# Two-layer transformer trunk: gated FFNs around three-branch mixing, 256 tokens

A Trainium2 kernel in Tile, and a series of changes to it. Each change is traced through the code, then its result is given.

The kernel runs two layers, each a gated FFN, a mixing block with three branches, and a second FFN, on 256 tokens of width 1024. Weights arrive by `nc.sync` DMA into `raw` tiles; ScalarE and VectorE split most of them into `hi` and `lo`, and TensorE forms each product of split operands with three matmuls into PSUM. In the FFN one or more 1024-wide gate/up column groups use `Seven`, a Winograd scheme of seven block products over sums of token blocks (`sh`, `sl`) and sums of weight blocks (`t1`, `t2`, `b12`). Tile derives all ordering from the order of accesses in the code, and each tag has a fixed slot count: `raw` 5, `hi` and `lo` 3 each, `s8` 7, `y` 3, `acc` 4. At the start, each slice of the first six weight tiles pops one entry of `opening` while any is left, which interleaves the `u.first` loads and the loads of `h` with the weight stream.

## The inputs

The reference program's inputs, by name, type and shape:

~~~text
x: float32 [1, 256, 1024]
positions: int32 [1, 256]
ffn1_norm: float32 [2, 1024]
ffn1_w_gate: float32 [2, 1024, 2816]
ffn1_w_up: float32 [2, 1024, 2816]
ffn1_w_down: float32 [2, 2816, 1024]
mix_norm: float32 [2, 1024]
w_in: float32 [2, 1024, 5536]
mla_q_norm: float32 [2, 256]
mla_w_uq: float32 [2, 256, 768]
mla_kv_norm: float32 [2, 128]
mla_w_ukv: float32 [2, 128, 1024]
diff_lambda_q1: float32 [2, 32]
diff_lambda_k1: float32 [2, 32]
diff_lambda_q2: float32 [2, 32]
diff_lambda_k2: float32 [2, 32]
diff_subln: float32 [2, 64]
pool_w: float32 [2, 4, 128, 128]
pool_b: float32 [2, 4, 128]
pool_scale: float32 [2, 512]
w_branch: float32 [2, 3, 512, 1024]
w_out: float32 [2, 1024, 1024]
ffn2_norm: float32 [2, 1024]
ffn2_w_gate: float32 [2, 1024, 2816]
ffn2_w_up: float32 [2, 1024, 2816]
ffn2_w_down: float32 [2, 2816, 1024]
final_norm: float32 [1024]
~~~

## The kernel

This version passes the check below. Parts that the changes do not touch are left out, as marked.

~~~python
import math
from contextlib import ExitStack
import numpy as np
import concourse.bass as bass
import concourse.tile as tile
from concourse import mybir
from concourse.masks import make_identity
from concourse._compat import with_exitstack
F32 = mybir.dt.float32
F32R = mybir.dt.float32r
I32 = mybir.dt.int32
BF16 = mybir.dt.bfloat16
AF = mybir.ActivationFunctionType
ALU = mybir.AluOpType
AX = mybir.AxisListType
P = 128
D = 1024
S = 256
DEPTH = 2
DFF = 2816
EPS = 1e-6
KD = D // P
KF = DFF // P
NH = 8
ROPE_HALF = 16
MLA_SCALE = 96.0 ** -0.5
DIFF_SCALE = 32.0 ** -0.5
NEG = -1e30
def sevens(layer, pre):
    return (2048,) if (layer, pre) == (0, "ffn1") else (1536,)
C_CQ, C_DQ, C_DK, C_DV, C_P, C_G = 0, 416, 928, 1440, 1952, 2464
SM_F1, SM_MX, SM_F2, SM_QN, SM_KVN, SM_SUB, SM_PB, SM_PS, SM_N = 0, 8, 16, 24, 26, 27, 28, 32, 36
SM_INV = SM_N * DEPTH
SM_RC = SM_INV + ROPE_HALF
SM_DS = SM_RC + 64
SM_SL = SM_DS + 4
SM_W = SM_SL + NH
def plan():
    tiles = []
    def add(name, layer, k, nk, c, nc_):
        tiles.append((name, layer, k, nk, c, nc_))
    def ffn(layer, pre):
        for c in range(0, 2 * DFF, 1024):
            blocks = range(c, min(c + 1024, 2 * DFF), 512)
            order = [(b, k) for k in (0, 4) for b in blocks] if c == 0 else [(b, k) for b in blocks for k in (0, 4)]
            if c // 2 in sevens(layer, pre):
                order = [(c, 0), (c + 512, 0), (c + 512, 4), (c, 4)]
            for b, k in order:
                add(f"{pre}_gu", layer, k, 4, b, 512)
        for half in range(2):
            for k in range(0, KF, 4):
                add(f"{pre}_w_down", layer, k, min(4, KF - k), half * 512, 512)
    for l in range(DEPTH):
        ffn(l, "ffn1")
        for c, n in ((C_CQ, 416), (C_P, 512), (C_DQ, 512)):
            for k in (0, 4):
# ... lines 57 to 73 left out
        ffn(l, "ffn2")
    return tiles
@with_exitstack
def trunk(ctx, tc, x, xt, positions, wall, small, lamrow, fnorm, out):
# ... lines 78 to 82 left out
    const = ctx.enter_context(tc.tile_pool(name="const", bufs=1))
    wp = ctx.enter_context(tc.tile_pool(name="wp", bufs=3))
    s8 = ctx.enter_context(tc.tile_pool(name="s8", bufs=1))
    tp = ctx.enter_context(tc.tile_pool(name="tp", bufs=2))
    sp = ctx.enter_context(tc.tile_pool(name="sp", bufs=4))
    pa = ctx.enter_context(tc.tile_pool(name="pa", bufs=4, space=bass.MemoryType.PSUM))
    pt = ctx.enter_context(tc.tile_pool(name="pt", bufs=3, space=bass.MemoryType.PSUM))
    po = ctx.enter_context(tc.tile_pool(name="po", bufs=1, space=bass.MemoryType.PSUM))
    def acc():
        return pa.tile([P, 512], F32, tag="acc", name="acc")
    def trp():
        return pt.tile([P, 512], F32, tag="tr", name="tr")
    def big(shape, dt, name):
        return s8.tile(shape, dt, tag="s8", name=name, bufs=7)
    def big2(shape, dt, name):
        return s8.tile(shape, dt, tag="y", name=name, bufs=3)
    h = const.tile([P, 2, D], F32, name="h")
    ident = const.tile([P, P], F32, name="ident")
    sm = const.tile([P, SM_W], F32, name="sm")
    mhalf = const.tile([P, 16], F32, name="mhalf")
    nc.scalar.dma_start(out=sm, in_=small)
    xT = s8.tile([P, KD, S], F32, tag="s8", name="xT", bufs=7)
    idle = const.tile([P, 256], BF16, name="idle")
    nc.vector.memset(idle, 0.0)
    ps_idle = trp()
    def idling(n):
        for i in range(n):
            nc.tensor.matmul(ps_idle[:, :256], lhsT=idle[:, :P], rhs=idle, start=True, stop=True)
    idling(24)
    make_identity(nc, ident)
    nc.vector.memset(mhalf, -0.5)
    def col(l, at, n=1):
        return sm[:, l * SM_N + at:l * SM_N + at + n]
    def wsrc(spec):
        _, _, _, nk, _, n = spec
        return wall[offs[spec]:offs[spec] + P * nk * n].rearrange("(p k n) -> p k n", p=P, k=nk)
    RAWS = 5
    latest = [None]
    def wraw(spec):
        latest[0] = spec
        raw = wp.tile([P, spec[3], spec[5]], F32, tag="raw", name="raw", bufs=RAWS)
        nc.sync.dma_start(out=raw, in_=wsrc(spec))
        return raw
    opening = []
    order_of = {t: i for i, t in enumerate(plan())}
    pending_splits = {}
    def wsplit(spec):
        if spec not in pending_splits:
            pending_splits[spec] = wsplit_now(spec)
        return pending_splits.pop(spec)
    def ahead():
        i = order_of[latest[0]] + 1
        if i < len(order_of):
            spec = plan()[i]
            pending_splits[spec] = wsplit_now(spec)
    def wsplit_now(spec):
        latest[0] = spec
        _, _, _, nk, _, n = spec
        raw = wp.tile([P, nk, n], F32, tag="raw", name="raw", bufs=RAWS)
        hi = wp.tile([P, nk, n], F32R, tag="hi", name="hi")
        lo = wp.tile([P, nk, n], F32R, tag="lo", name="lo")
        first = offs[spec] < 6 * P * 2048
        fl = lambda a: a.rearrange("p k n -> p (k n)")
        rawf, hif, lof = fl(raw), fl(hi), fl(lo)
        def split(ks):
            nc.scalar.copy(out=hif[:, ks], in_=rawf[:, ks])
            nc.vector.tensor_tensor(out=lof[:, ks], in0=rawf[:, ks], in1=hif[:, ks].bitcast(F32), op=ALU.subtract)
        if first:
            for k in range(nk):
                nc.sync.dma_start(out=raw[:, k], in_=wsrc(spec)[:, k])
                split(slice(k * n, (k + 1) * n))
                if opening:
                    opening.pop(0)()
            return hi, lo
        nc.sync.dma_start(out=raw, in_=wsrc(spec))
        step = nk * n // (1 if spec[0].startswith("ffn") else 2)
        for k in range(0, nk * n, step):
            split(slice(k, k + step))
        return hi, lo
    def mm3(ps, lh, ll, rh, rl, start, stop):
        nc.tensor.matmul(ps, lhsT=lh, rhs=rh, start=start, stop=False)
        nc.tensor.matmul(ps, lhsT=lh, rhs=rl, start=False, stop=False)
        nc.tensor.matmul(ps, lhsT=ll, rhs=rh, start=False, stop=stop)
    flat = lambda a: a.rearrange("p k n -> p (k n)")
    def parts(x):
        hi = wp.tile([P, 4, 512], F32R, tag="hi", name="hi")
        lo = wp.tile([P, 4, 512], F32R, tag="lo", name="lo")
        nc.scalar.copy(out=flat(hi), in_=flat(x))
        nc.vector.tensor_tensor(out=flat(lo), in0=flat(x), in1=flat(hi).bitcast(F32), op=ALU.subtract)
        return hi, lo
    class Seven:
        def __init__(self, xh, xl):
            self.xh, self.xl = xh, xl
            self.sh = None
        def stream(self, uh, ul):
            uf = big2([P, KD, S], F32, "uf")
            f = lambda a: a.rearrange("p k s -> p (k s)")
            nc.vector.tensor_tensor(out=f(uf), in0=f(uh).bitcast(F32), in1=f(ul).bitcast(F32), op=ALU.add)
            sf = big2([P, 4, 4, P], F32, "sf")
            a = lambda i, j: uf[:, 4 * j:4 * j + 4, i * P:(i + 1) * P]
            for dst, x, y, op in ((0, a(1, 0), a(1, 1), ALU.add), (1, sf[:, 0], a(0, 0), ALU.subtract),
                                  (2, a(0, 0), a(1, 0), ALU.subtract), (3, a(0, 1), sf[:, 1], ALU.subtract)):
                nc.vector.tensor_tensor(out=sf[:, dst], in0=x, in1=y, op=op)
            self.sh = big([P, 4, 4, P], F32R, "sh")
            self.sl = big([P, 4, 4, P], F32R, "sl")
            g = lambda x: x.rearrange("p s k q -> p (s k q)")
            nc.scalar.copy(out=g(self.sh), in_=g(sf))
            nc.vector.tensor_tensor(out=g(self.sl), in0=g(sf), in1=g(self.sh).bitcast(F32), op=ALU.subtract)
        def sums(self, specs):
            s11, s12, s22, self.s21 = specs
            self.b12, self.b11, self.b22 = wraw(s12), wraw(s11), wraw(s22)
            self.t1 = big2([P, 4, 512], F32, "t1")
            self.t2 = big([P, 4, 512], F32, "t2")
            sub = lambda o, x, y: nc.vector.tensor_tensor(out=flat(o), in0=flat(x), in1=flat(y), op=ALU.subtract)
            sub(self.t1, self.b12, self.b11)
            sub(self.t2, self.b22, self.t1)
            sub(self.b12, self.b22, self.b12)
        def more(self):
            self.p1 = parts(self.b11)
            self.b21 = wraw(self.s21)
            self.p5 = parts(self.t1)
        def product(self, ps, s, w, onto=False):
            for k in range(4):
                if isinstance(s, tuple):
                    tk = slice(s[0] * P, (s[0] + 1) * P)
                    xh, xl = self.xh(4 * s[1] + k)[:, tk], self.xl(4 * s[1] + k)[:, tk]
                else:
                    xh, xl = self.sh[:, s, k], self.sl[:, s, k]
                wh, wl = w[0][:, k, :], w[1][:, k, :]
                for n, (x, y) in enumerate(((xh, wh), (xh, wl), (xl, wh))):
                    nc.tensor.matmul(ps, lhsT=x, rhs=y, start=not onto and k == 0 and n == 0, stop=k == 3 and n == 2,
                                     skip_group_check=onto)
        def run(self, between):
            add = lambda o, x, y: nc.vector.tensor_tensor(out=o, in0=x, in1=y, op=ALU.add)
            tile_ = lambda name: tp.tile([P, 512], F32, tag="U", name=name, bufs=4)
            a = acc()
            self.product(a, (0, 0), self.p1)
            m1 = tile_("m1")
            nc.scalar.copy(out=m1, in_=a)
            p2 = parts(self.b21)
            d = acc()
            self.product(d, 0, self.p5)
            m5 = tile_("m5")
            nc.scalar.copy(out=m5, in_=d)
            between()
            p6 = parts(self.t2)
            self.product(a, (0, 1), p2, True)
            nc.vector.tensor_tensor(out=flat(self.t1), in0=flat(self.b21), in1=flat(self.t2), op=ALU.subtract)
            p3 = parts(self.b22)
            b = acc()
            self.product(b, 1, p6)
            u2 = tile_("u2")
            add(u2, b, m1)
            p4 = parts(self.t1)
            self.product(d, 3, p3, True)
            p7 = parts(self.b12)
            c = acc()
            self.product(c, (1, 1), p4)
            add(u2, d, u2)
            self.product(b, 2, p7, True)
            ahead()
            c21 = tile_("c21")
            add(m1, b, m1)
            add(m5, m1, m5)
            add(c21, c, m1)
            return (a, u2), (c21, m5)
    def gemm_tokens(specs, xh, xl, n, before=None, tail=1, early=None):
        ps = [acc(), acc()]
        last = specs[-1][2] + specs[-1][3] - 1
        parts = [[s] for s in specs[:-tail]] + [specs[-tail:]]
        for part in parts:
            w = [(s[2] + j, hi[:, j, :], lo[:, j, :]) for s in part for hi, lo in (wsplit(s),) for j in range(s[3])]
            if before and part is parts[-1]:
                before()
            if early and part is parts[0]:
                early()
            order = [(k, wh, wl, t) for k, wh, wl in w for t in range(2)]
            if part is parts[-1]:
                order.sort(key=lambda o: o[3])
            for k, wh, wl, t in order:
                tk = slice(t * P, (t + 1) * P)
                mm3(ps[t][:, :n], xh(k)[:, tk], xl(k)[:, tk], wh, wl, k == 0, k == last)
        return ps
    def rsqrt_mean(dst, src, n):
        nc.vector.tensor_scalar(out=dst, in0=src, scalar1=1.0 / n, scalar2=EPS, op0=ALU.mult, op1=ALU.add)
        nc.gpsimd.tensor_tensor(out=dst, in0=dst, in1=mhalf[:, :dst.shape[1]], op=ALU.pow)
    class Norm:
        def __init__(self, l, at):
            self.l, self.at = l, at
            self.hi = big([P, KD, S], F32R, "uhi")
            self.lo = big([P, KD, S], F32R, "ulo")
            self.ss = sp.tile([P, 2, 2], F32, tag="ss", name="ss", bufs=2)
        def half(self, n):
            for j in range(2):
# ... lines 277 to 283 left out
                for i in range(2):
                    k = n * 4 + j * 2 + i
                    g = col(self.l, self.at + k)
                    src = ps[:, i * S:(i + 1) * S]
                    nc.scalar.activation(out=self.hi[:, k, :], in_=src, func=AF.Identity, scale=g)
                    nc.vector.scalar_tensor_tensor(
                        out=self.lo[:, k, :], in0=src, scalar=g, in1=self.hi[:, k, :].bitcast(F32),
                        op0=ALU.mult, op1=ALU.subtract)
            self.squares(n)
        def first(self, k):
            g = col(self.l, self.at + k)
            nc.sync.dma_start(out=xT[:, k, :], in_=xt[k * P:(k + 1) * P])
            nc.vector.tensor_scalar(out=self.hi[:, k, :], in0=xT[:, k, :], scalar1=g, scalar2=None, op0=ALU.mult)
            nc.vector.scalar_tensor_tensor(out=self.lo[:, k, :], in0=xT[:, k, :], scalar=g,
                                           in1=self.hi[:, k, :].bitcast(F32), op0=ALU.mult, op1=ALU.subtract)
        def squares(self, n):
            for t in range(2):
                sq = tp.tile([P, 512], F32, tag="C", name="sq")
                nc.scalar.activation(out=sq, in_=h[:, t, n * 512:(n + 1) * 512], func=AF.Square,
                                     accum_out=self.ss[:, n, t:t + 1])
        def factor(self):
            self.r = sp.tile([P, 2], F32, tag="r", name="r", bufs=2)
            nc.vector.tensor_tensor(out=self.r, in0=self.ss[:, 0, :], in1=self.ss[:, 1, :], op=ALU.add)
            rsqrt_mean(self.r, self.r, D)
        def row(self):
            dg = tp.tile([P, 2, P], F32, tag="C", name="dg")
            for t in range(2):
                nc.vector.tensor_scalar(out=dg[:, t, :], in0=ident, scalar1=self.r[:, t:t + 1], scalar2=None, op0=ALU.mult)
            prb = trp()
            nc.tensor.matmul(prb[:, :S], lhsT=ones, rhs=dg.rearrange("p t q -> p (t q)"), start=True, stop=True)
            rb = tp.tile([P, S], F32, tag="rb", name="rb", bufs=1)
            nc.vector.tensor_copy(out=rb, in_=prb[:, :S])
            return rb
        def xh(self, k):
            return self.hi[:, k, :]
        def xl(self, k):
            return self.lo[:, k, :]
    def split_evac(hi, lo, src, scale=None):
        if scale is None:
            nc.scalar.copy(out=hi, in_=src)
            nc.vector.tensor_tensor(out=lo, in0=src, in1=hi.bitcast(F32), op=ALU.subtract)
        else:
            nc.scalar.activation(out=hi, in_=src, func=AF.Identity, scale=scale)
            nc.vector.scalar_tensor_tensor(out=lo, in0=src, scalar=scale, in1=hi.bitcast(F32),
                                           op0=ALU.mult, op1=ALU.subtract)
    def ffn(l, pre, u, following, midway=None):
        ghi, glo = [], []
        opened = bool(opening)
        def turned(c, g):
            for j in range(0, g[0].shape[1] // P, 2):
                ptr = trp()
                for i in range(2):
                    for t in range(2):
                        nc.tensor.transpose(out=ptr[:, (i * 2 + t) * P:(i * 2 + t + 1) * P],
                                            in_=g[t][:, (j + i) * P:(j + i + 1) * P], identity=ident)
                k = c // P + j
                if k % 8 == 0:
                    ghi.append(big([P, 8, S], F32R, "ghi"))
                    glo.append(big2([P, 8, S], F32R, "glo"))
                split_evac(ghi[k // 8][:, k % 8:k % 8 + 2, :].rearrange("p k s -> p (k s)"),
                           glo[k // 8][:, k % 8:k % 8 + 2, :].rearrange("p k s -> p (k s)"), ptr)
        pending = None
        for c in range(0, DFF, 512):
            n = min(512, DFF - c)
            if c == 1024 and midway:
                midway(g[0][:, :2])
            spec = lambda b, k: (f"{pre}_gu", l, k, 4, b, 512)
            if c == 0:
                ps = [[b() for _ in range(2)] for b in (acc, trp)]
                for k0 in (0, 4):
                    for m in range(2):
                        wh, wl = wsplit(spec(m * 512, k0))
                        for k in range(4):
                            for t in range(2):
                                tk = slice(t * P, (t + 1) * P)
                                mm3(ps[m][t], u.xh(k0 + k)[:, tk], u.xl(k0 + k)[:, tk], wh[:, k, :], wl[:, k, :],
                                    k0 + k == 0, k0 + k == KD - 1)
                if opened:
                    u.squares(0)
                    u.squares(1)
                u.factor()
                seven = Seven(u.xh, u.xl)
                if sevens(l, pre)[0] == 1024:
                    seven.stream(u.hi, u.lo)
            elif c in sevens(l, pre):
                rows = seven.run(lambda: turned(*pending))
                ps = [[rows[t][m] for t in range(2)] for m in range(2)]
            elif n == 512:
                ps = []
                if c + 512 in sevens(l, pre):
                    at = 2 * c + 1024
                    last = latest[0]
                    seven.sums([spec(at, 0), spec(at + 512, 0), spec(at + 512, 4), spec(at, 4)])
                    latest[0] = last
                for m in range(2):
                    ps.append(gemm_tokens([spec(2 * c + m * 512, k) for k in (0, 4)], u.xh, u.xl, 512))
                    if m == 0:
                        turned(*pending)
                        if c == 512 and not seven.sh:
                            seven.stream(u.hi, u.lo)
            else:
                both = gemm_tokens([spec(2 * c, k) for k in (0, 4)], u.xh, u.xl, 512, lambda: turned(*pending))
                ps = [[b[:, m * n:(m + 1) * n] for b in both] for m in range(2)]
            if c + 512 in sevens(l, pre):
                seven.more()
            elif c not in sevens(l, pre):
                ahead()
            g = []
            for t in range(2):
                r = u.r[:, t:t + 1]
                sg = tp.tile([P, n], F32, tag="B", name="sg")
                nc.scalar.activation(out=sg, in_=ps[0][t], func=AF.Silu, scale=r)
                gt = tp.tile([P, n], F32, tag="A", name="g", bufs=4)
                nc.vector.scalar_tensor_tensor(out=gt, in0=ps[1][t], scalar=r, in1=sg, op0=ALU.mult, op1=ALU.mult)
                g.append(gt)
            pending = c, g
        nxt = following() if following else None
        for half in range(2):
            pd = gemm_tokens([(f"{pre}_w_down", l, k, min(4, KF - k), half * 512, 512) for k in range(0, KF, 4)],
                             lambda k: ghi[k // 8][:, k % 8, :], lambda k: glo[k // 8][:, k % 8, :], 512,
                             tail=1 if nxt else 2, early=(lambda: turned(*pending)) if half == 0 else None)
            for t in range(2):
                hs = h[:, t, half * 512:(half + 1) * 512]
                nc.vector.scalar_tensor_tensor(out=hs, in0=pd[t], scalar=0.5, in1=hs, op0=ALU.mult, op1=ALU.add)
            if nxt:
                nxt.half(half)
            elif l == DEPTH - 1 and pre == "ffn2":
                last_half(half)
        return nxt
    cosk = const.tile([P, 2, ROPE_HALF], F32, name="cosk")
    sink = const.tile([P, 2, ROPE_HALF], F32, name="sink")
    cosq = const.tile([P, 2, ROPE_HALF], F32, name="cosq")
    sinq = const.tile([P, 2, ROPE_HALF], F32, name="sinq")
    mask = const.tile([P, S], F32, name="mask")
    ndist = const.tile([P, 2, S], F32, name="ndist")
    neglam = const.tile([P, DEPTH], F32, name="neglam")
    subc = const.tile([P, DEPTH], F32, name="subc")
    groups = [(0, range(p, NH, 2), P) for p in range(2)]
    groups += [(1, range(p + 4 * j, p + 4 * j + 4, 2), S) for j in range(2) for p in range(2)]
    def tables(after):
        pi = sp.tile([P, 2], I32, tag="pi", name="pi", bufs=1)
        pr = tp.tile([P, S], I32, tag="C", name="pr")
# ... lines 426 to 430 left out
        ci = sp.tile([P, 2, 2], I32, tag="ci", name="ci", bufs=1)
        cf = sp.tile([P, 2, 2], F32, tag="cf", name="cf", bufs=1)
        ri = tp.tile([P, 2, S], I32, tag="C", name="ri")
        rf = tp.tile([P, 2, S], F32, tag="B", name="rf")
# ... lines 435 to 438 left out
        for t in range(2):
            nc.vector.tensor_scalar(out=part[:, t, 0, :], in0=rf[:, 0, :], scalar1=cf[:, 0, t:t + 1], scalar2=4096.0,
                                    op0=ALU.subtract, op1=ALU.mult)
            nc.vector.tensor_scalar(out=part[:, t, 1, :], in0=rf[:, 1, :], scalar1=cf[:, 1, t:t + 1], scalar2=None,
                                    op0=ALU.subtract)
            nc.vector.tensor_tensor(out=part[:, t, 0, :], in0=part[:, t, 0, :], in1=part[:, t, 1, :], op=ALU.add)
            nc.vector.scalar_tensor_tensor(out=ndist[:, t, :], in0=part[:, t, 0, :], scalar=-1.0, in1=part[:, t, 0, :],
# ... lines 446 to 451 left out
        pf = sp.tile([P, 2], F32, tag="pf", name="pf", bufs=1)
        nc.vector.tensor_copy(out=pf, in_=pi)
        ang = sp.tile([P, 2, ROPE_HALF], F32, tag="ang", name="ang", bufs=1)
        kk = sp.tile([P, 2, ROPE_HALF], F32, tag="kk", name="kk", bufs=1)
# ... lines 456 to 462 left out
        for bits in (5, 13, 21, 40):
            c = math.floor(rest * 2.0 ** bits) / 2.0 ** bits if bits < 40 else rest
            rest -= c
            nc.vector.scalar_tensor_tensor(out=ang, in0=kk, scalar=-c, in1=ang, op0=ALU.mult, op1=ALU.add)
# ... lines 467 to 474 left out
        lr = tp.tile([P, DEPTH, 4, 32], F32, tag="C", name="lr")
        nc.scalar.dma_start(out=lr.rearrange("p l f d -> p (l f d)"), in_=lamrow.broadcast_to([P, DEPTH * P]))
        lpr = tp.tile([P, DEPTH, 2, 32], F32, tag="C", name="lpr")
        nc.vector.tensor_tensor(out=lpr, in0=lr[:, :, 0::2, :], in1=lr[:, :, 1::2, :], op=ALU.mult)
        le = sp.tile([P, DEPTH, 2], F32, tag="le", name="le", bufs=1)
        nc.vector.tensor_reduce(out=le, in_=lpr, axis=AX.X, op=ALU.add)
        nc.scalar.activation(out=le, in_=le, func=AF.Exp)
        for l in range(DEPTH):
            li = 0.8 - 0.6 * math.exp(-0.3 * l)
            nc.vector.tensor_tensor(out=neglam[:, l:l + 1], in0=le[:, l, 1:2], in1=le[:, l, 0:1], op=ALU.subtract)
            nc.vector.tensor_scalar(out=neglam[:, l:l + 1], in0=neglam[:, l:l + 1], scalar1=-li, scalar2=None, op0=ALU.add)
            nc.vector.tensor_scalar(out=subc[:, l:l + 1], in0=col(l, SM_SUB), scalar1=1.0 - li, scalar2=None, op0=ALU.mult)
    def rope(eng, dst1, dst2, x1, x2, cos, sin, shape, out_shape=None):
        tmp = [sp.tile(shape, F32, tag="rt", name="rt", bufs=4) for _ in range(4)]
        eng.tensor_tensor(out=tmp[0], in0=x1, in1=cos, op=ALU.mult)
        eng.tensor_tensor(out=tmp[1], in0=x2, in1=sin, op=ALU.mult)
        eng.tensor_tensor(out=tmp[2], in0=x2, in1=cos, op=ALU.mult)
        eng.tensor_tensor(out=tmp[3], in0=x1, in1=sin, op=ALU.mult)
        b = [t.broadcast_to(out_shape) if out_shape else t for t in tmp]
        eng.tensor_tensor(out=dst1, in0=b[0], in1=b[1], op=ALU.subtract)
        eng.tensor_tensor(out=dst2, in0=b[2], in1=b[3], op=ALU.add)
    def mixing(l, u, following):
        wi = lambda c, n: [("w_in", l, k, 4, c, n) for k in (0, 4)]
        ps = gemm_tokens(wi(C_CQ, 416), u.xh, u.xl, 416)
        u.factor()
        rb = u.row()
        sq2 = sp.tile([P, 2, 2], F32, tag="sq2", name="sq2", bufs=2)
        r2 = sp.tile([P, 2], F32, tag="r2", name="r2", bufs=2)
        nc.vector.tensor_tensor(out=r2, in0=u.r, in1=u.r, op=ALU.mult)
        for t in range(2):
            for i, (a, b) in enumerate(((0, 256), (256, 384))):
                sq = tp.tile([P, 512], F32, tag="C", name="sq")
# ... lines 507 to 514 left out
        for t in range(2):
            nc.vector.tensor_scalar(out=sq2[:, t, :], in0=sq2[:, t, :], scalar1=u.r[:, t:t + 1], scalar2=None, op0=ALU.mult)
            c = tp.tile([P, 512], F32, tag="B", name="c")
            nc.vector.tensor_scalar(out=c[:, :256], in0=ps[t][:, :256], scalar1=sq2[:, t, 0:1], scalar2=None, op0=ALU.mult)
            nc.vector.tensor_scalar(out=c[:, 256:384], in0=ps[t][:, 256:384], scalar1=sq2[:, t, 1:2], scalar2=None, op0=ALU.mult)
            kr = sp.tile([P, 32], F32, tag="kr", name="kr", bufs=2)
# ... lines 521 to 524 left out
        cTh = tp.tile([P, 3, S], F32R, tag="cTh", name="cTh", bufs=1)
        cTl = tp.tile([P, 3, S], F32R, tag="cTl", name="cTl", bufs=1)
# ... lines 527 to 534 left out
        def gemm_dims(c, evac):
            w = [wsplit(spec) for spec in wi(c, 512)]
            for j in range(2):
                ps = acc()
                for i in range(2):
                    m = j * 2 + i
                    for k in range(KD):
                        wh, wl = w[k // 4]
                        mm3(ps[:, i * S:(i + 1) * S], wh[:, k % 4, m * P:(m + 1) * P], wl[:, k % 4, m * P:(m + 1) * P],
                            u.xh(k), u.xl(k), k == 0, k == KD - 1)
                evac(j, ps.rearrange("p (i s) -> p i s", i=2))
        def scaled(dst, const_):
            def evac(j, ps):
                for i in range(2):
                    nc.vector.scalar_tensor_tensor(out=dst[:, j * 2 + i, :], in0=ps[:, i, :], scalar=const_(j * 2 + i), in1=rb,
                                                   op0=ALU.mult, op1=ALU.mult)
            return evac
# ... lines 552 to 570 left out
        for t in range(2):
            cb = cosq[:, t:t + 1, :].broadcast_to([P, 4, 16])
            sb = sinq[:, t:t + 1, :].broadcast_to([P, 4, 16])
            for j in range(2):
# ... lines 575 to 579 left out
                qn = tp.tile([P, 4, 96], F32, tag="qn", name="qn", bufs=4)
                qns.append((t, j, qn))
                qr = sp.tile([P, 4, 32], F32, tag="qr", name="qr", bufs=2)
# ... lines 583 to 604 left out
        def scores_mla(g):
            qt, hds, nk = groups[g]
            ps = trp()
            for i, hd in enumerate(hds):
                nc.tensor.matmul(ps[:, i * nk:(i + 1) * nk], lhsT=qT[:, hd, qt * P:(qt + 1) * P], rhs=kT[:, hd, :nk],
                                 start=True, stop=True)
            return ps
        def scores_diff(g):
            qt, hds, nk = groups[g]
            ps = [trp(), trp()]
            for i, hd in enumerate(hds):
                for m in range(2):
                    a = ((hd % 2) * 2 + m) * 32
                    nc.tensor.matmul(ps[m][:, i * nk:(i + 1) * nk], lhsT=dqT[a:a + 32, hd // 2, qt * P:(qt + 1) * P],
                                     rhs=dkT[a:a + 32, hd // 2, :nk], start=True, stop=True)
            return ps
        def softmax(g, ps, bias, sums, slope):
            qt, hds, nk = groups[g]
            nh = len(hds)
            e = tp.tile([P, 512], F32, tag="A", name="e", bufs=4)
            mx = sp.tile([P, 4], F32, tag="mx", name="mx")
# ... lines 626 to 637 left out
        def attend(g, e, v, o):
# ... lines 639 to 642 left out
            eT = tp.tile([P, 512], F32, tag="C", name="eT")
# ... lines 644 to 650 left out
        def heads(ap):
            return ap.rearrange("p (h d) -> p h d", h=NH)
        def over64(ap):
            return ap.rearrange("p (h o) -> p h o", o=1).broadcast_to([P, NH, 64])
        def finish(branch, qt, o1, scale):
            y = yT[branch]
            ptr = trp()
            for j in range(4):
                nc.tensor.transpose(out=ptr[:, j * P:(j + 1) * P], in_=o1[:, j * P:(j + 1) * P], identity=ident)
            split_evac(y[:, 0, :, qt * P:(qt + 1) * P], y[:, 1, :, qt * P:(qt + 1) * P],
                       ptr.rearrange("p (j q) -> p j q", j=4), scale)
        def normalised(o, sums):
            rs = sp.tile([P, NH], F32, tag="rs", name="rs")
            nc.vector.reciprocal(out=rs, in_=sums)
            o1 = tp.tile([P, 512], F32, tag="B", name="o1")
            nc.vector.tensor_tensor(out=heads(o1), in0=heads(o), in1=over64(rs), op=ALU.mult)
            return o1
        yT[0] = big2([P, 2, 4, S], F32R, "y0")
        late = []
        for qt in range(2):
            o = po.tile([P, 512], F32, tag="o", name="o")
            sums = sp.tile([P, NH], F32, tag="sum", name="sums")
# ... lines 673 to 704 left out
        for j in range(2):
            ps = acc()
            for i in range(2):
                g = 2 * j + i
                nc.tensor.matmul(ps[:, i * S:(i + 1) * S], lhsT=pw[:, g, :], rhs=pT[:, g, :], start=True, stop=True)
            y = tp.tile([P, 2, S], F32, tag="C", name="yp")
            for i in range(2):
# ... lines 712 to 716 left out
        for qt in range(2):
            o = po.tile([P, 512], F32, tag="o", name="o")
            s0 = sp.tile([P, NH], F32, tag="sum", name="s0")
            s1 = sp.tile([P, NH], F32, tag="sum1", name="s1", bufs=2)
            for g in range(6):
# ... lines 722 to 726 left out
                sc = scores_diff(g)
                e0 = softmax(g, sc[0], bs, s0[:, sl2], True)
                e1 = softmax(g, sc[1], bs, s1[:, sl2], True)
                cf = sp.tile([P, 4], F32, tag="cfd", name="cfd")
                nc.vector.reciprocal(out=cf[:, :nh], in_=s1[:, sl2])
# ... lines 732 to 739 left out
            sq = tp.tile([P, 512], F32, tag="C", name="sq")
            nc.vector.tensor_tensor(out=sq, in0=o1, in1=o1, op=ALU.mult)
            hs = sp.tile([P, NH], F32, tag="hs", name="hs")
# ... lines 743 to 748 left out
        rh = sp.tile([P, 2], F32, tag="rh", name="rh", bufs=2)
# ... lines 750 to 757 left out
        def merged(half):
            for j in range(2):
                ptr = trp()
                for i in range(2):
                    for t in range(2):
                        nc.tensor.transpose(out=ptr[:, (i * 2 + t) * P:(i * 2 + t + 1) * P],
                                            in_=m[:, half, t, (2 * j + i) * P:(2 * j + i + 1) * P], identity=ident)
                split_evac(mT[half][:, 0, 2 * j:2 * j + 2, :].rearrange("p k s -> p (k s)"),
                           mT[half][:, 1, 2 * j:2 * j + 2, :].rearrange("p k s -> p (k s)"), ptr, 0.5)
        m = big([P, 2, 2, 512], F32, "m")
        mT = big([P, 2, 4, S], F32R, "mT0"), big([P, 2, 4, S], F32R, "mT1")
        for half in range(2):
            for n, i in enumerate((2, 0, 1)):
                while n == 2 and late:
                    finish(*late.pop(0))
                ps = gemm_tokens([(f"w_branch{i}", l, 0, 4, half * 512, 512)],
                                 lambda k: yT[i][:, 0, k, :], lambda k: yT[i][:, 1, k, :], 512)
                if half and n == 0:
                    merged(0)
                for t in range(2):
# ... lines 778 to 781 left out
                    else:
                        tmp = tp.tile([P, 512], F32, tag="C", name="tmp")
# ... lines 784 to 786 left out
        for half in range(2):
            ps = gemm_tokens([("w_out", l, k, 4, half * 512, 512) for k in (0, 4)],
                             lambda k: mT[k // 4][:, 0, k % 4, :], lambda k: mT[k // 4][:, 1, k % 4, :], 512,
                             (lambda: merged(1)) if half == 0 else None)
            for t in range(2):
                hs = h[:, t, half * 512:(half + 1) * 512]
                nc.vector.tensor_tensor(out=hs, in0=ps[t], in1=hs, op=ALU.add)
            nxt.half(half)
        return nxt
    ones = const.tile([P, P], F32, name="ones")
    nc.vector.memset(ones, 1.0)
    hf = {}
    def last_half(n):
        if n == 0:
            hf["fn"] = big([P, D], F32, "fn")
            nc.scalar.dma_start(out=hf["fn"], in_=fnorm.broadcast_to([P, D]))
            hf["ss"] = sp.tile([P, 2, 2], F32, tag="ss", name="ss", bufs=2)
            hf["o"] = big([P, 2, D], F32, "of")
            hf["r"] = sp.tile([P, 2], F32, tag="r", name="r", bufs=2)
        ss, o, r = hf["ss"], hf["o"], hf["r"]
        ns = slice(n * 512, (n + 1) * 512)
        for t in range(2):
            sq = tp.tile([P, 512], F32, tag="C", name="sq")
            nc.scalar.activation(out=sq, in_=h[:, t, ns], func=AF.Square, accum_out=ss[:, n, t:t + 1])
            rt, s_ = r[:, t:t + 1], ss[:, n, t:t + 1]
            nc.vector.tensor_tensor(out=o[:, t, ns], in0=h[:, t, ns], in1=hf["fn"][:, ns], op=ALU.mult)
            if n == 0:
                nc.vector.tensor_scalar(out=rt, in0=s_, scalar1=1.0 / D, scalar2=EPS, op0=ALU.mult, op1=ALU.add)
                continue
            nc.vector.scalar_tensor_tensor(out=rt, in0=s_, scalar=1.0 / D, in1=rt, op0=ALU.mult, op1=ALU.add)
            nc.gpsimd.tensor_tensor(out=rt, in0=rt, in1=mhalf[:, :1], op=ALU.pow)
            nc.vector.tensor_scalar(out=o[:, t, :512], in0=o[:, t, :512], scalar1=rt, scalar2=None, op0=ALU.mult)
            nc.sync.dma_start(out=out[t * P:(t + 1) * P, :512], in_=o[:, t, :512])
            nc.scalar.activation(out=o[:, t, 512:], in_=o[:, t, 512:], func=AF.Identity, scale=rt)
            nc.scalar.dma_start(out=out[t * P:(t + 1) * P, 512:], in_=o[:, t, 512:])
    u = Norm(0, SM_F1)
    u.first(0)
    opening += [lambda: None] + [lambda k=k: u.first(k) for k in range(1, KD)] + [lambda: None] * 4
    opening += [lambda t=t, n=n: nc.sync.dma_start(out=h[:, t, n * 512:(n + 1) * 512],
                                                   in_=x[t * P:(t + 1) * P, n * 512:(n + 1) * 512])
                for n in range(2) for t in range(2)]
    for l in range(DEPTH):
        u = ffn(l, "ffn1", u, lambda: Norm(l, SM_MX), tables if l == 0 else None)
        u = mixing(l, u, lambda: Norm(l, SM_F2))
        u = ffn(l, "ffn2", u, (lambda: Norm(l + 1, SM_F1)) if l + 1 < DEPTH else None)
def packed_weights(inputs):
    arrays = {k: inputs[k] for k in ("ffn1_w_down", "w_in", "mla_w_uq", "w_out", "ffn2_w_down")}
    for pre in ("ffn1", "ffn2"):
        w = [inputs[f"{pre}_w_{n}"] for n in ("gate", "up")]
        arrays[f"{pre}_gu"] = np.concatenate([m[:, :, c:c + 512] for c in range(0, DFF, 512) for m in w], axis=2)
    ukv = inputs["mla_w_ukv"].reshape(DEPTH, P, NH, 2, 64)
    arrays["ukv"] = ukv.transpose(0, 1, 3, 2, 4).reshape(DEPTH, P, 1024)
    arrays["pool"] = inputs["pool_w"].reshape(DEPTH, 4 * P, P)
    for i in range(3):
        arrays[f"w_branch{i}"] = inputs["w_branch"][:, i]
    parts = []
    for name, l, k, nk, c, n in plan():
        block = arrays[name][l, k * P:(k + nk) * P, c:c + n]
        parts.append(block.reshape(nk, P, n).transpose(1, 0, 2).reshape(-1))
    return np.concatenate(parts)
def packed_small(inputs):
    small = np.zeros((P, SM_W), np.float32)
    for l in range(DEPTH):
        b = l * SM_N
        for at, name in ((SM_F1, "ffn1_norm"), (SM_MX, "mix_norm"), (SM_F2, "ffn2_norm"), (SM_QN, "mla_q_norm"),
                         (SM_KVN, "mla_kv_norm"), (SM_PB, "pool_b"), (SM_PS, "pool_scale")):
            v = inputs[name][l].reshape(-1, P)
            small[:, b + at:b + at + v.shape[0]] = v.T
        small[:64, b + SM_SUB] = inputs["diff_subln"][l]
        small[64:, b + SM_SUB] = inputs["diff_subln"][l]
# ... lines 857 to 861 left out
    for g in range(4):
        small[:, SM_RC + g * 16:SM_RC + (g + 1) * 16] = np.float32(1) / np.minimum(np.arange(16) + 1, 2 << g).astype(np.float32)
    return small
def kernel(**inputs):
    import concourse.bacc as bacc
# ... lines 867 to 878 left out
    aps = [nc.dram_tensor(k, a.shape, mybir.dt.from_np(a.dtype), kind="ExternalInput").ap() for k, a in arrays.items()]
    out = nc.dram_tensor("out", (S, D), F32, kind="ExternalOutput").ap()
    with tile.TileContext(nc) as tc:
        trunk(tc, *aps, out)
    r = run_bass_kernel_spmd(nc, [arrays], core_ids=[0])
    return r.results[0]["out"].reshape(1, S, D)
~~~

## The check

Each version is built for the chip and then run in the instruction-level simulator with its race detector on. The run must end, and the outputs must be finite and agree with the reference within bounds. A version can fail by a data race (a PSUM bank conflict among them), a semaphore race, a deadlock, NaN or inf, wrong values, a read of memory that it has not written, or a refusal by the build. The simulator fills memory that was never written with NaN and refuses most reads of bytes that still belong to an earlier tile. Tile gives a tile its slot at its first write; tiles of one tag take their slots in the order in which the code first writes them, while other ready work may be reordered; a deadlock over slots is found when the kernel is built.

## Change 1, to the kernel above

~~~diff
--- before.py
+++ after.py
@@ -27,7 +27,7 @@
 DIFF_SCALE = 32.0 ** -0.5
 NEG = -1e30
 def sevens(layer, pre):
-    return (2048,) if (layer, pre) == (0, "ffn1") else (1536,)
+    return (2048,) if (layer, pre) == (0, "ffn1") else (1024, 2048)
 C_CQ, C_DQ, C_DK, C_DV, C_P, C_G = 0, 416, 928, 1440, 1952, 2464
 SM_F1, SM_MX, SM_F2, SM_QN, SM_KVN, SM_SUB, SM_PB, SM_PS, SM_N = 0, 8, 16, 24, 26, 27, 28, 32, 36
 SM_INV = SM_N * DEPTH
@@ -197,8 +197,8 @@
             sub(self.t1, self.b12, self.b11)
             sub(self.t2, self.b22, self.t1)
             sub(self.b12, self.b22, self.b12)
+            self.p1 = parts(self.b11)
         def more(self):
-            self.p1 = parts(self.b11)
             self.b21 = wraw(self.s21)
             self.p5 = parts(self.t1)
         def product(self, ps, s, w, onto=False):
@@ -219,33 +219,33 @@
             self.product(a, (0, 0), self.p1)
             m1 = tile_("m1")
             nc.scalar.copy(out=m1, in_=a)
-            p2 = parts(self.b21)
+            p6 = parts(self.t2)
             d = acc()
             self.product(d, 0, self.p5)
             m5 = tile_("m5")
             nc.scalar.copy(out=m5, in_=d)
+            nc.vector.tensor_tensor(out=flat(self.t1), in0=flat(self.b21), in1=flat(self.t2), op=ALU.subtract)
             between()
-            p6 = parts(self.t2)
-            self.product(a, (0, 1), p2, True)
-            nc.vector.tensor_tensor(out=flat(self.t1), in0=flat(self.b21), in1=flat(self.t2), op=ALU.subtract)
-            p3 = parts(self.b22)
+            p7 = parts(self.b12)
             b = acc()
             self.product(b, 1, p6)
-            u2 = tile_("u2")
-            add(u2, b, m1)
+            p2 = parts(self.b21)
+            add(m1, b, m1)
+            c = acc()
+            self.product(c, 2, p7)
+            p3 = parts(self.b22)
+            u3 = tile_("u3")
+            add(u3, c, m1)
+            self.product(a, (0, 1), p2, True)
             p4 = parts(self.t1)
+            add(m5, u3, m5)
             self.product(d, 3, p3, True)
-            p7 = parts(self.b12)
-            c = acc()
-            self.product(c, (1, 1), p4)
-            add(u2, d, u2)
-            self.product(b, 2, p7, True)
+            self.product(c, (1, 1), p4, True)
             ahead()
-            c21 = tile_("c21")
-            add(m1, b, m1)
-            add(m5, m1, m5)
-            add(c21, c, m1)
-            return (a, u2), (c21, m5)
+            c12 = tile_("c12")
+            add(c12, d, m1)
+            add(m1, c, m1)
+            return (a, c12), (m1, m5)
     def gemm_tokens(specs, xh, xl, n, before=None, tail=1, early=None):
         ps = [acc(), acc()]
         last = specs[-1][2] + specs[-1][3] - 1
@@ -381,6 +381,9 @@
                         turned(*pending)
                         if c == 512 and not seven.sh:
                             seven.stream(u.hi, u.lo)
+                    elif c + 512 in sevens(l, pre):
+                        at = 2 * c + 1024
+                        seven.sums([spec(at, 0), spec(at + 512, 0), spec(at + 512, 4), spec(at, 4)])
             else:
                 both = gemm_tokens([spec(2 * c, k) for k in (0, 4)], u.xh, u.xl, 512, lambda: turned(*pending))
                 ps = [[b[:, m * n:(m + 1) * n] for b in both] for m in range(2)]
@@ -821,7 +824,7 @@
             nc.scalar.dma_start(out=out[t * P:(t + 1) * P, 512:], in_=o[:, t, 512:])
     u = Norm(0, SM_F1)
     u.first(0)
-    opening += [lambda: None] + [lambda k=k: u.first(k) for k in range(1, KD)] + [lambda: None] * 4
+    opening += [lambda k=k: u.first(k) for k in range(1, KD)] + [lambda: None] * 5
     opening += [lambda t=t, n=n: nc.sync.dma_start(out=h[:, t, n * 512:(n + 1) * 512],
                                                    in_=x[t * P:(t + 1) * P, n * 512:(n + 1) * 512])
                 for n in range(2) for t in range(2)]
~~~

The change sets most `sevens` to `(1024, 2048)`, adds a `seven.sums` call after the second `gemm_tokens`, takes `p1` in `sums`, reorders `run`, and starts `opening` with `u.first(1)`. Two things are to be checked: whether `m1`, `m5`, `t1` and PSUM tile `c` hold the needed partial results at every read in `run`, and whether both `sums` calls get their `raw`, `hi`, `lo`, `s8` and `y` slots.

In `run`, `a` receives M1 and is copied to `m1`; `d` receives M5 and is copied to `m5`. `self.p5 = parts(self.t1)` stands in `more`, so T1 is read before `t1` becomes B21−T2. `add(m1, b, m1)` gives M1+M6, and `add(u3, c, m1)` reads `c` while it holds M7 alone. The later product on `c` uses `start=False`; `c` fills one bank, and the Trainium skill's PSUM page says only TensorE changes the has_written bits, so it adds. `add(c12, d, m1)` precedes `add(m1, c, m1)`. Every read finds its Winograd partial.

The second `sums` rebinds every name, so the first call's tiles have their last access inside that call. Counted in code order, the peaks are `raw` 3 of 5, `hi` and `lo` 2 of 3, `s8` 7 of 7 (`u.hi`, `u.lo`, `sh`, `sl`, two `ghi`, `t2`) and `y` 3 of 3 (two `glo`, `t1`). Each slot waits only on earlier code.

`opening` holds 7+5+4 = 16 entries, and the four `c == 0` splits pop 16.

Verdict: it passes the check.

Result: the version passed the check.

## Change 2, on top of change 1

~~~diff
--- before.py
+++ after.py
@@ -27,7 +27,7 @@
 DIFF_SCALE = 32.0 ** -0.5
 NEG = -1e30
 def sevens(layer, pre):
-    return (2048,) if (layer, pre) == (0, "ffn1") else (1024, 2048)
+    return (2048,) if (layer, pre) == (0, "ffn1") else (1536,)
 C_CQ, C_DQ, C_DK, C_DV, C_P, C_G = 0, 416, 928, 1440, 1952, 2464
 SM_F1, SM_MX, SM_F2, SM_QN, SM_KVN, SM_SUB, SM_PB, SM_PS, SM_N = 0, 8, 16, 24, 26, 27, 28, 32, 36
 SM_INV = SM_N * DEPTH
@@ -370,11 +370,6 @@
                 ps = [[rows[t][m] for t in range(2)] for m in range(2)]
             elif n == 512:
                 ps = []
-                if c + 512 in sevens(l, pre):
-                    at = 2 * c + 1024
-                    last = latest[0]
-                    seven.sums([spec(at, 0), spec(at + 512, 0), spec(at + 512, 4), spec(at, 4)])
-                    latest[0] = last
                 for m in range(2):
                     ps.append(gemm_tokens([spec(2 * c + m * 512, k) for k in (0, 4)], u.xh, u.xl, 512))
                     if m == 0:
~~~

The change returns most `sevens` to `(1536,)` and deletes the `seven.sums` call before the `gemm_tokens` loop, leaving the one after its second pass. Two things are to be checked: whether `latest[0]`, no longer restored after `sums`, makes the next `ahead` split the spec that is consumed next, and whether `t1`, `t2` and `p1` get their slots beside `ghi`, `glo`, `sh` and `sl`.

`sums` calls `wraw(s12), wraw(s11), wraw(s22)`, leaving `latest[0]` at `s22`. The same iteration then takes `if c + 512 in sevens(l, pre):` and `more`, whose `wraw(self.s21)` sets it to `s21`; the `ahead` in the `elif` is not taken. The next `ahead` is the one in `run`. `plan` orders the group as `(c, 0), (c + 512, 0), (c + 512, 4), (c, 4)`, so `s21` is its last tile. For 1536 the successor is column 4096 at k 0, the first `wsplit` of `c` = 2048; for 2048 it is column 5120, the first of `c` = 2560. The right spec is split.

`stream` now runs at `c == 512`, after `turned` wrote `glo`: `glo`, `uf`, `sf` fill 3 of 3 `y` slots. Later the peak is two `glo` and `t1`, again 3. In `s8` the peak is `u.hi`, `u.lo`, `sh`, `sl`, two `ghi` and `t2`: 7 of 7. `p1` and `p5` hold 2 of 3 `hi` and `lo` slots, and `product` on `p1` frees one. Every slot's previous owner has its last access in earlier code, so no wait closes a circle.

Verdict: it passes the check.

Result: the version passed the check.

## Change 3, to the kernel above

~~~diff
--- before.py
+++ after.py
@@ -27,7 +27,7 @@
 DIFF_SCALE = 32.0 ** -0.5
 NEG = -1e30
 def sevens(layer, pre):
-    return (2048,) if (layer, pre) == (0, "ffn1") else (1536,)
+    return (2048,) if (layer, pre) == (0, "ffn1") else (1024, 2048)
 C_CQ, C_DQ, C_DK, C_DV, C_P, C_G = 0, 416, 928, 1440, 1952, 2464
 SM_F1, SM_MX, SM_F2, SM_QN, SM_KVN, SM_SUB, SM_PB, SM_PS, SM_N = 0, 8, 16, 24, 26, 27, 28, 32, 36
 SM_INV = SM_N * DEPTH
@@ -381,6 +381,9 @@
                         turned(*pending)
                         if c == 512 and not seven.sh:
                             seven.stream(u.hi, u.lo)
+                    elif c + 512 in sevens(l, pre):
+                        at = 2 * c + 1024
+                        seven.sums([spec(at, 0), spec(at + 512, 0), spec(at + 512, 4), spec(at, 4)])
             else:
                 both = gemm_tokens([spec(2 * c, k) for k in (0, 4)], u.xh, u.xl, 512, lambda: turned(*pending))
                 ps = [[b[:, m * n:(m + 1) * n] for b in both] for m in range(2)]
@@ -821,7 +824,8 @@
             nc.scalar.dma_start(out=out[t * P:(t + 1) * P, 512:], in_=o[:, t, 512:])
     u = Norm(0, SM_F1)
     u.first(0)
-    opening += [lambda: None] + [lambda k=k: u.first(k) for k in range(1, KD)] + [lambda: None] * 4
+    opening += [lambda: None] * 2 + [lambda: u.first(1), lambda: (u.first(2), u.first(3))]
+    opening += [lambda k=k: u.first(k) for k in range(4, KD)] + [lambda: None] * 4
     opening += [lambda t=t, n=n: nc.sync.dma_start(out=h[:, t, n * 512:(n + 1) * 512],
                                                    in_=x[t * P:(t + 1) * P, n * 512:(n + 1) * 512])
                 for n in range(2) for t in range(2)]
~~~

The change sets most `sevens` to `(1024, 2048)`, adds a second `seven.sums` call after the second `gemm_tokens`, and regroups the early `u.first` calls in `opening`. Two things are to be checked: whether the `raw`, `t1` and `t2` tiles of the first `sums` call are released before the second needs their slots, and whether every `u.first(k)` and `h` DMA is issued before its first reader.

In the first `sums` call the three `raw` tiles and `t1` are last touched by the three `sub` lines, and `t2` by the second of them. The second call rebinds all five names before `more` and `run` use them, so the first set is released before the second is written. With the second set live, `raw` holds `b12`, `b11`, `b22`, and `b21` is written only after `p1` has read `b11` for the last time: 3 of 5. At `c` = 1536, `y` holds two `glo` and `t1`, 3 of 3, and `s8` holds `u.hi`, `u.lo`, `sh`, `sl`, two `ghi` and `t2`, 7 of 7. No slot waits on later code.

`opening` has 2 + 2 + 4 + 4 + 4 = 16 entries. The first `wsplit` pops two empty entries, `u.first(1)`, and the pair `u.first(2), u.first(3)`, ahead of the products on k 0 to 3. The second pops `u.first(4)` to `u.first(7)`, ahead of k 4 to 7. The third pops four empty entries and the fourth all four `h` loads. `u.squares(0)` follows that loop, so each reader comes after its writer.

Verdict: it passes the check.

Result: the version passed the check.

## Change 4, on top of change 3

~~~diff
--- before.py
+++ after.py
@@ -197,8 +197,8 @@
             sub(self.t1, self.b12, self.b11)
             sub(self.t2, self.b22, self.t1)
             sub(self.b12, self.b22, self.b12)
+            self.p1 = parts(self.b11)
         def more(self):
-            self.p1 = parts(self.b11)
             self.b21 = wraw(self.s21)
             self.p5 = parts(self.t1)
         def product(self, ps, s, w, onto=False):
@@ -824,8 +824,7 @@
             nc.scalar.dma_start(out=out[t * P:(t + 1) * P, 512:], in_=o[:, t, 512:])
     u = Norm(0, SM_F1)
     u.first(0)
-    opening += [lambda: None] * 2 + [lambda: u.first(1), lambda: (u.first(2), u.first(3))]
-    opening += [lambda k=k: u.first(k) for k in range(4, KD)] + [lambda: None] * 4
+    opening += [lambda: None] + [lambda k=k: u.first(k) for k in range(1, KD)] + [lambda: None] * 4
     opening += [lambda t=t, n=n: nc.sync.dma_start(out=h[:, t, n * 512:(n + 1) * 512],
                                                    in_=x[t * P:(t + 1) * P, n * 512:(n + 1) * 512])
                 for n in range(2) for t in range(2)]
~~~

The change moves `self.p1 = parts(self.b11)` from `more` into `sums`, which is called twice per seven, and restores the original `opening` list. Two things are to be checked: whether the `hi` and `lo` tiles of both `p1` splits get slots among three without a cyclic wait, and whether the sixteen `opening` entries are all popped before `u.squares` reads `h`.

At the first `sums`, one `hi` and `lo` pair is already held by the split that `ahead` made, and `p1` takes a second. That `p1` is rebound by the second call and no `product` reads it, so its last access is the subtract inside `parts`. The first `wsplit` in the loop takes the pair from `ahead` and each later one adds a pair; each pair is read by its own `mm3` calls and finished. At the second `sums`, `p1` is the only live pair; `p5` in `more` makes two. In `run`, `self.product(a, (0, 0), self.p1)` ends `p1` before `p2` is split, so two stay live, and each later split likewise follows the end of an older pair. The peak is 2 of 3, and every slot waits only on earlier code: no cycle.

`opening` holds 1 + 7 + 4 + 4 = 16 entries. The `c == 0` loop calls `wsplit` four times on tiles of four slices, and each slice pops one entry: 16 pops. The fourth call pops the four `h` DMAs. `u.squares(0)` and `u.squares(1)` stand after that loop, so all of `h` has been written when they read it.

Verdict: it passes the check.

Result: the version passed the check.

## Change 5, on top of change 3

~~~diff
--- before.py
+++ after.py
@@ -197,8 +197,8 @@
             sub(self.t1, self.b12, self.b11)
             sub(self.t2, self.b22, self.t1)
             sub(self.b12, self.b22, self.b12)
+            self.p1 = parts(self.b11)
         def more(self):
-            self.p1 = parts(self.b11)
             self.b21 = wraw(self.s21)
             self.p5 = parts(self.t1)
         def product(self, ps, s, w, onto=False):
@@ -381,9 +381,6 @@
                         turned(*pending)
                         if c == 512 and not seven.sh:
                             seven.stream(u.hi, u.lo)
-                    elif c + 512 in sevens(l, pre):
-                        at = 2 * c + 1024
-                        seven.sums([spec(at, 0), spec(at + 512, 0), spec(at + 512, 4), spec(at, 4)])
             else:
                 both = gemm_tokens([spec(2 * c, k) for k in (0, 4)], u.xh, u.xl, 512, lambda: turned(*pending))
                 ps = [[b[:, m * n:(m + 1) * n] for b in both] for m in range(2)]
~~~

The change moves `self.p1 = parts(self.b11)` into `sums` and deletes the later `seven.sums` call, leaving the one before the `gemm_tokens` loop. Two things are to be checked: whether `wsplit` can proceed through that loop while `p1` keeps one of three `hi` and `lo` slots, and whether `t1`, `t2`, `b12` and `b22` can stay live beside `ghi`, `glo` and the streamed `raw` tiles.

When the single `sums` call writes `p1`, one other `hi` and `lo` pair is live, the split made by `ahead`. `gemm_tokens` has `tail=1`, so each part holds one spec: its pair is returned by `wsplit`, read by eight `mm3` calls, and finished before the next part. Through both passes the live pairs are `p1` and one streamed pair. `more` adds `p5` after the last streamed pair ends. The peak is 2 of 3, so `wsplit` always has a slot while `p1` waits for `run`.

`b11` ends at `p1`, leaving `b12` and `b22` live with one streamed `raw`, then `b21`: never more than 3 of 5 there. `turned` runs between the passes. At `c` = 512 it adds the first `ghi` and `glo`; at `c` = 1536 the second. There `s8` holds `u.hi`, `u.lo`, `sh`, `sl`, `t2` and two `ghi`, 7 of 7, and `y` holds `t1` and two `glo`, 3 of 3. The third `ghi` and `glo` come at `c` = 2560, after `run` has read `t1` and `t2` for the last time.

Verdict: it passes the check.

Result: the version passed the check.

## Change 6, on top of change 2

~~~diff
--- before.py
+++ after.py
@@ -27,7 +27,7 @@
 DIFF_SCALE = 32.0 ** -0.5
 NEG = -1e30
 def sevens(layer, pre):
-    return (2048,) if (layer, pre) == (0, "ffn1") else (1536,)
+    return (2048,) if (layer, pre) == (0, "ffn1") else (1024, 2048)
 C_CQ, C_DQ, C_DK, C_DV, C_P, C_G = 0, 416, 928, 1440, 1952, 2464
 SM_F1, SM_MX, SM_F2, SM_QN, SM_KVN, SM_SUB, SM_PB, SM_PS, SM_N = 0, 8, 16, 24, 26, 27, 28, 32, 36
 SM_INV = SM_N * DEPTH
@@ -197,8 +197,8 @@
             sub(self.t1, self.b12, self.b11)
             sub(self.t2, self.b22, self.t1)
             sub(self.b12, self.b22, self.b12)
+        def more(self):
             self.p1 = parts(self.b11)
-        def more(self):
             self.b21 = wraw(self.s21)
             self.p5 = parts(self.t1)
         def product(self, ps, s, w, onto=False):
@@ -819,7 +819,7 @@
             nc.scalar.dma_start(out=out[t * P:(t + 1) * P, 512:], in_=o[:, t, 512:])
     u = Norm(0, SM_F1)
     u.first(0)
-    opening += [lambda k=k: u.first(k) for k in range(1, KD)] + [lambda: None] * 5
+    opening += [lambda: None] + [lambda k=k: u.first(k) for k in range(1, KD)] + [lambda: None] * 7
     opening += [lambda t=t, n=n: nc.sync.dma_start(out=h[:, t, n * 512:(n + 1) * 512],
                                                    in_=x[t * P:(t + 1) * P, n * 512:(n + 1) * 512])
                 for n in range(2) for t in range(2)]
~~~

The change sets most `sevens` to `(1024, 2048)`, moves `p1` back into `more`, and gives `opening` a leading empty entry and seven empty entries before the `h` loads. Two things are to be checked: whether every DMA into `h` is issued before `u.squares` reads it, and whether `p1`, `p5` and `p6` obtain their `hi` and `lo` slots in the order `more` and `run` write them.

`opening` becomes 1 + 7 + 7 + 4 = 19 entries: an empty one, seven `u.first` calls at indices 1 to 7, seven empty ones, and the `h` loads at indices 15 to 18. The `c == 0` loop calls `wsplit` four times on tiles with `nk` = 4, and each slice pops one entry, so indices 0 to 15 are popped. Of the four loads only `h[:, 0, 0:512]` has been issued.

`u.squares(0)` comes next. For `t` = 0 it reads that block; for `t` = 1 it reads `h[:, 1, 0:512]`, whose load is index 16. Indices 16 to 18 are popped by the `ahead()` later in the same iteration, when it splits the fifth weight tile. In code order that DMA follows the read, so Tile makes the write wait for the read.

In `more`, `p1` then `p5` take two of three `hi` and `lo` slots, and `run` finishes `product` on `p1` before `p6` adds another, so two stay live. That place is sound; the read of unloaded `h` in `u.squares(0)` decides.

Verdict: it reads memory that it has not written, or goes out of bounds.

Result: the version read memory that it had not written, or went out of bounds.

~~~text
RuntimeError: Attempt to read data for sbuf tensor h_79 (id: 6) accessed memory that's uninitialized
~~~
